# A change to a kernel

A Trainium2 kernel in Tile. Each change is traced through the code before it is run; then its result is given, and at the end why.

## The inputs

From the reference program:

~~~python
D_MODEL = 1024
BATCH = 1
SEQ = 1024
DEPTH = 1
GRID_W = 64
D_MIX = D_MODEL
D_CONV = D_MIX // 2
D_ATTN = D_MIX - D_CONV
HEAD_DIM = 64
N_HEADS = D_ATTN // HEAD_DIM
CONV_WIDTH = 31
NA_ROWS = 8
NA_COLS = 16
D_FF = -(-8 * D_MODEL // (3 * 256)) * 256
D_IN = 2 * D_CONV + 3 * D_ATTN
EPS = 1e-6
kernel_name = "hybrid_conformer_conv_neighbourhood_attn_block"
_drawn_inputs = setup_inputs
def setup_inputs(seed: int = 0) -> dict:
    key = jax.random.key(seed)
    ks = jax.random.split(key, 16)
    f32 = jnp.float32
    n = lambda k, shape, s: (jax.random.normal(k, shape, f32) * s).astype(f32)
    return {
        "x": n(ks[0], (BATCH, SEQ, D_MODEL), 1.0),
        "norm1_g": 1.0 + n(ks[1], (DEPTH, D_MODEL), 0.02),
        "w_in": n(ks[2], (DEPTH, D_MODEL, D_IN), D_MODEL ** -0.5),
        "q_norm_g": 1.0 + n(ks[3], (DEPTH, HEAD_DIM), 0.02),
        "k_norm_g": 1.0 + n(ks[4], (DEPTH, HEAD_DIM), 0.02),
        "rpb": n(ks[5], (DEPTH, N_HEADS, 2 * NA_ROWS - 1, 2 * NA_COLS - 1), 0.1),
        "dw_kernel": n(ks[6], (DEPTH, CONV_WIDTH, D_CONV), CONV_WIDTH ** -0.5),
        "dw_bias": n(ks[7], (DEPTH, D_CONV), 0.02),
        "conv_ln_g": 1.0 + n(ks[8], (DEPTH, D_CONV), 0.02),
        "conv_ln_b": n(ks[9], (DEPTH, D_CONV), 0.02),
        "w_out": n(ks[10], (DEPTH, D_MIX, D_MODEL), D_MIX ** -0.5),
        "norm2_g": 1.0 + n(ks[11], (DEPTH, D_MODEL), 0.02),
        "w_gate": n(ks[12], (DEPTH, D_MODEL, D_FF), D_MODEL ** -0.5),
        "w_up": n(ks[13], (DEPTH, D_MODEL, D_FF), D_MODEL ** -0.5),
        "w_down": n(ks[14], (DEPTH, D_FF, D_MODEL), D_FF ** -0.5),
    }
def setup_inputs(seed=0):
    import zlib
    import numpy as np
    out = dict(_drawn_inputs(seed))
    spreads = {}
    factors = {'norm1_g': 5.151,
     'q_norm_g': 8.0,
     'k_norm_g': 8.0,
     'rpb': 5.783,
     'dw_bias': 11.391,
     'conv_ln_g': 19.796,
     'conv_ln_b': 19.197,
     'norm2_g': 4.093}
    for name, (base, spread) in spreads.items():
        noise = np.random.default_rng([zlib.crc32(name.encode()), seed]).standard_normal(out[name].shape)
        drawn = base * np.exp(spread * noise) if base else spread * noise
        out[name] = __import__('jax').numpy.asarray(drawn.astype(out[name].dtype))
    for name, factor in factors.items():
        out[name] = (out[name] * factor).astype(out[name].dtype)
    return out
~~~

## The kernel

This version passes the check below. Parts that the changes do not touch are left out, as marked.

~~~python
import numpy as np
import concourse.bass as bass
import concourse.tile as tile
from concourse import bacc, bass_utils, mybir
F32 = mybir.dt.float32
F32R = mybir.dt.float32r
AF = mybir.ActivationFunctionType
OP = mybir.AluOpType
PSUM = bass.MemoryType.PSUM
P = 128
D = 1024
S = 1024
KB = D // P
DC = 512
NH = 8
HD = 64
CW = 31
FF = 2816
FB = FF // P
EPS = 1e-6
NEG = -1e30
GW = 64
AR = (11, 12)
SIDE = (16, 17, 18, 19, 20, 21, 22)
WIN = ((0, 23), (8, 31), (24, 31), (40, 24))
NCOL = (23, 31, 24)
def layout(v):
    f = {k: np.asarray(a)[0] for k, a in v.items()}
    w_in = f["w_in"]
    ag = w_in[:, :2 * DC].reshape(KB, P, 8, P).transpose(2, 1, 0, 3)
    qkv = w_in[:, 2 * DC:].reshape(4, 2, P, 3, 512).transpose(3, 0, 2, 1, 4)
    gu = np.stack([f["w_gate"], f["w_up"]]).reshape(2, KB, P, FB, P).transpose(3, 0, 2, 1, 4)
    wd = f["w_down"].reshape(FB, P, D)
    par = np.concatenate([
        f["norm1_g"].reshape(KB, P).T,
        f["dw_kernel"].reshape(CW, 4, P).transpose(2, 1, 0).reshape(P, 4 * CW),
        f["dw_bias"].reshape(4, P).T,
        f["conv_ln_g"].reshape(4, P).T,
        f["conv_ln_b"].reshape(4, P).T,
        np.concatenate([f["q_norm_g"]] * 2)[:, None],
        np.concatenate([f["k_norm_g"]] * 2)[:, None],
        f["norm2_g"].reshape(KB, P).T,
    ], axis=1)
    xt = f["x"].T.reshape(4, 2, P, 2, 512).transpose(3, 0, 2, 1, 4)
    out = {
        "x": f["x"],
        "xp": f["x"].reshape(2, 8, 4, 16, D).transpose(4, 0, 2, 3, 1).reshape(KB, P, S),
        "xt": xt,
        "xa": np.concatenate([xt[0, 0, :, 0, :256], f["norm1_g"][:2 * P].reshape(2, P).T], axis=1),
        "ag": ag.reshape(8, P, KB * P),
        "qkv": qkv.reshape(3, 4, P, 1024),
        "wo": f["w_out"],
        "gu": gu.reshape(FB, 2, P, KB * P),
        "wd": wd,
        "rpb": f["rpb"],
        "par": par,
    }
    return {k: np.ascontiguousarray(a) for k, a in out.items()}
def body(tc, a):
    from contextlib import ExitStack
    with ExitStack() as ctx:
        build(ctx, tc, a)
def build(ctx, tc, a):
    nc = tc.nc
    pe, act, dve, pool = nc.tensor, nc.scalar, nc.vector, nc.gpsimd
    sb = ctx.enter_context(tc.tile_pool(name="sb", bufs=1))
    ps = ctx.enter_context(tc.tile_pool(name="ps", bufs=1, space=PSUM))
    ctx.enter_context(tc.manual_schedule())
    dr = ctx.enter_context(tc.tile_pool(name="dr", bufs=1, space=bass.MemoryType.DRAM))
    def T(tag, shape, bufs, name, dt=F32):
        return sb.tile(shape, dt, tag=tag, bufs=bufs, name=name)
    def G(name, dt=F32):
        return T("G", [P, 1024], 21, name, dt)
    def R(name):
        return T("R", [P, 1024], 4, name)
    def H(name, dt=F32):
        return T("H", [P, 4096], 7, name, dt)
    def ST(name, dt=F32):
        return T("st", [P, 512], 5, name, dt)
    def SM(name, n=8):
        return T("sm", [P, 8], 12, name)[:, :n]
    def mm(name):
        return ps.tile([P, 512], F32, tag="mm", bufs=4, name=name)
    def tp(name):
        return ps.tile([P, 512], F32, tag="tp", bufs=2, name=name)
    def cv(name):
        return ps.tile([P, 1024], F32, tag="cv", bufs=1, name=name)
    def split(hi, lo, src, sub=(pool,)):
        act.copy(hi, src)
        n = src.shape[-1] // len(sub)
        for i, eng in enumerate(sub):
            sl = slice(i * n, (i + 1) * n)
            eng.tensor_tensor(*[w[..., sl] for w in (lo, src, hi.bitcast(F32))], OP.subtract)
    def mac(acc, l, r, start, stop):
        (lh, ll), (rh, rl) = l, r
        pe.matmul(acc, lh, rh, start=start, stop=False, skip_group_check=True)
        pe.matmul(acc, lh, rl, start=False, stop=False, skip_group_check=True)
        pe.matmul(acc, ll, rh, start=False, stop=stop, skip_group_check=True)
    def lr(w):
        return w[:, :512], w[:, 512:]
    woven = []
    def weave():
        if woven:
            woven.pop(0)()
    def unravel():
        while woven:
            weave()
    chunks, raws = [], {}
    pos = [0, 0]
    def want(src, name, dst, sub=(pool,)):
        chunks.append((src, name, dst, sub))
    def issue():
        if pos[0] < len(chunks):
            src, name, _, _ = chunks[pos[0]]
            if pos[0] not in raws:
                raws[pos[0]] = R(name + "r")
            d = raws[pos[0]]
            if len(src.shape) == 3:
                d = d.rearrange("p (k m) -> p k m", k=src.shape[1])
            sl = slice(512 if name == "wk0" else 0, None)
            nc.sync.dma_start(d[:, sl], src[:, sl])
            pos[0] += 1
    def take(n=1, ahead=True):
        for _ in range(n):
            i = pos[1]
            while pos[0] <= i:
                issue()
            _, _, dst, sub = chunks[i]
            hi, lo = dst()
            split(hi, lo, raws.pop(i), sub)
            pos[1] += 1
            if ahead and pos[0] < i + 4:
                issue()
    def take_parts(jobs, n=4, sub=pool):
        i = pos[1]
        hi, lo = chunks[i][2]()
        w = 1024 // n
        def part(o):
            sl = slice(o, o + w)
            split(hi[:, sl], lo[:, sl], raws[i][:, sl], (sub,))
            if o + w == 1024:
                raws.pop(i)
                issue()
        pos[1] += 1
        jobs.extend(lambda o=o: part(o) for o in range(0, 1024, w))
    def g_pair(name, into):
        def dst():
            hl = (G(name + "h", F32R), G(name + "l", F32R))
            into.append(hl)
            return hl
        return dst
    def quad(name, into):
        held, n = [], [0]
        def dst():
            if not held:
                held.append(H(name, F32R))
            o = n[0] * 2048
            n[0] += 1
            hl = (held[0][:, o:o + 1024], held[0][:, o + 1024:o + 2048])
            into.append(hl)
            return hl
        return dst
    wn = {n: [] for n in range(3)}
    wag = {(i, c): [] for i in range(2) for c in range(4)}
    wkq, w0q = quad("wkq", wn[1]), quad("w0q", wn[0])
    for k2 in range(4):
        want(a["qkv"][1, k2], f"wk{k2}", wkq if k2 < 2 else g_pair(f"wk{k2}", wn[1]), (dve, pool))
    for c in range(4):
        for i in (1, 0):
            want(a["ag"][4 * i + c], f"ag{i}{c}", g_pair(f"ag{i}{c}", wag[i, c]))
    for n in (0, 2):
        for k2 in range(4):
            want(a["qkv"][n, k2], f"w{n}{k2}", w0q if n == 0 and k2 < 2 else g_pair(f"w{n}{k2}", wn[n]))
    wo, woq = {}, []
    def wo_dst(d, k0):
        def dst():
            if (d, k0 // 4) == (1, 1):
                if not woq:
                    woq.append(H(f"wo{d}{k0}", F32R))
                o = k0 % 4 * 1024
                hl = (woq[0][:, o:o + 1024], woq[0][:, o + 1024:o + 2048])
            else:
                hl = (G(f"wo{d}{k0}h", F32R), G(f"wo{d}{k0}l", F32R))
            for j in range(2):
                wo[d, k0 + j] = [w[:, j * 512:(j + 1) * 512] for w in hl]
            return hl
        return dst
    for d in range(2):
        for k0 in (4, 6, 0, 2):
            want(a["wo"][k0 * P:(k0 + 2) * P, d * 512:(d + 1) * 512].rearrange("(k p) m -> p k m", p=P),
                 f"wo{d}{k0}", wo_dst(d, k0), (pool,) * 4 if d == 0 and k0 < 4 else (dve,) if d == 1 else (pool,))
    hT = [[H(f"hT{h}{w}", F32R).rearrange("p (k s) -> p k s", s=512) for w in range(2)] for h in range(2)]
    x_t, xr = {}, {}
    FIRST, SECOND, ALL = slice(0, 256), slice(256, 512), slice(0, 512)
    def load_x(t):
        x_t[t] = G(f"x{t}")
        nc.sync.dma_start(x_t[t], a["x"][t * P:(t + 1) * P, :])
    def load_xt(h, kp, sl):
        if (h, kp) not in xr:
            xr[h, kp] = G(f"xt{h}{kp}").rearrange("p (k s) -> p k s", s=512)
        ks = slice(1, 2) if (h, kp, sl) == (0, 0, FIRST) else slice(0, 2)
        nc.sync.dma_start(xr[h, kp][:, ks, sl], a["xt"][h, kp][:, ks, sl])
# ... lines 203 to 225 left out
    act.activation(warm, eps, AF.Sqrt)
    pool.memset(ones, 1.0)
    run_up = tp("up")
    for _ in range(9):
        pe.matmul(run_up[:, :P], ones, ones, start=True, stop=True)
    pool.affine_select(ident, ones, pattern=[[-1, P]], compare_op=OP.is_equal, fill=0.0,
                       base=0, channel_multiplier=1)
    qgs = T("qgs", [P, 1], 1, "qgs")
    t1 = [dr.tile([NH, 16, 15, ncol], F32, name=f"t1{ty}") for ty, ncol in enumerate(NCOL)]
    tf = {(rh, ty): dr.tile([16, 8, NH, AR[rh] * NCOL[ty]], F32, name=f"tf{rh}{ty}")
          for rh in range(2) for ty in range(3)}
    def rstd_of(ss, scale, name):
        n = ss.shape[-1]
        sd = SM(name + "d", n)
        act.activation(sd, ss, AF.Sqrt, bias=eps, scale=scale)
        r = SM(name + "r", n)
        dve.reciprocal(r, sd)
        return r
    r1 = T("r1", [P, 8], 1, "r1")
    def h_split(h, k, sl):
        src, g = xr[h, k // 2][:, k % 2, sl], g1[:, k:k + 1]
        if (h, sl) == (0, FIRST) and k < 2:
            g = xa[:, 256 + k:257 + k]
            if k == 0:
                src = xa[:, :256]
        hi, lo = [w[:, k, sl] for w in hT[h]]
        act.activation(hi, src, AF.Copy, scale=g)
        dve.scalar_tensor_tensor(lo, src, g, hi.bitcast(F32), OP.mult, OP.subtract)
    def bn_sum(t, ss=None):
        st, mv = T("bn", [P, 2, 6], 2, f"sb{t}"), SM(f"sv{t}", 2)
        ss = SM(f"s1{t}", 1) if ss is None else ss
        for i in range(2):
            dve.bn_stats(st[:, i], x_t[t][:, i * 512:(i + 1) * 512])
        dve.bn_aggr(mv, st)
        dve.scalar_tensor_tensor(ss, mv[:, 0:1], mv[:, 0:1], mv[:, 1:2], OP.mult, OP.add)
        return ss, 1.0
    def sq_sum(t, ss=None):
        ss = SM(f"s1{t}", 1) if ss is None else ss
        act.activation(cv(f"j{t}"), x_t[t], AF.Square, accum_out=ss)
        return ss, 1.0 / D
    def stats1(t):
        root1(t, *(bn_sum if t % 2 else sq_sum)(t))
    def root1(t, ss, scale):
        n = ss.shape[-1]
        sd = SM(f"sd1{t}", n)
        act.activation(sd, ss, AF.Sqrt, bias=eps, scale=scale)
        dve.reciprocal(r1[:, t:t + n], sd)
    rb = []
    def r_rows(h):
        if not rb:
            rb.append(G("rb"))
        pt = tp(f"rb{h}")
        for i in range(4):
            pe.transpose(pt[:, i * P:(i + 1) * P], r1[:, 4 * h + i:4 * h + i + 1].to_broadcast([P, P]), ident)
        dve.tensor_copy(rb[0][:, h * 512:(h + 1) * 512], pt)
    def nat(n, t, bank=mm):
        z = bank(f"z{n}{t}")
        h, o = divmod(t * P, 512)
        for k in range(KB):
            mac(z, [q[:, k, o:o + P] for q in hT[h]],
                [q[:, (k % 2) * 512:(k % 2) * 512 + 512] for q in wn[n][k // 2]], k == 0, k == KB - 1)
            weave()
        return z
    u = []
    def span(t):
        lo, hi = max(0, 15 - t), min(S, S + 15 - t)
        return slice(lo, hi), slice(lo + t - 15, hi + t - 15)
    cs, cr = [], []
    def channel_sum(c):
        if c == 1:
            cs.append(G("cs"))
        if c > 0:
            pool.tensor_tensor(cs[0], u[0][0] if c == 1 else cs[0], u[c][0], OP.add)
    def sum_split(h):
        if h == 0:
            cr.extend([G("crh", F32R), G("crl", F32R), ST("onesr", F32R)[:, :P]])
            dve.tensor_scalar(cr[2], ident, 0.0, 1.0, op0=OP.mult, op1=OP.add)
        split(*[w[:, h * 512:(h + 1) * 512] for w in cr[:2] + cs])
    def conv_taps():
        for c in range(4):
            while len(u) <= c or not u[c][1]:
                yield False
            uc = u[c][0]
            acc = cv(f"cv{c}")
# ... lines 310 to 323 left out
    def side_taps():
        for c in range(4):
# ... lines 326 to 328 left out
            pa = G(f"pa{c}")
            aside.append([pa, False])
            for n, t in enumerate(SIDE):
                o, i = span(t)
                if n == 0:
                    pool.memset(pa[:, S - 1:], 0.0)
                    act.activation(pa[:, o], uc[:, i], AF.Copy, scale=dwk[:, c, t:t + 1])
                else:
                    pr = G(f"pr{c}{t}")
                    act.activation(pr[:, o], uc[:, i], AF.Copy, scale=dwk[:, c, t:t + 1])
                    pool.tensor_tensor(pa[:, o], pa[:, o], pr[:, o], OP.add)
                aside[c][1] = n == len(SIDE) - 1
                yield
    sides = side_taps()
    def side():
        next(sides, None)
    conv = conv_taps()
    def pump(n):
        for _ in range(n):
            if not next(conv, False):
                return
    qT, kT = H("qT").rearrange("p (c s) -> p c s", s=S), H("kT").rearrange("p (c s) -> p c s", s=S)
    def head_sq(n, t, z):
        sq, ss = ST(f"sq{n}{t}"), SM(f"s{n}{t}")
        r = r1[:, t:t + 1]
        if n == 1 and t < 4:
            act.activation(sq, z, AF.Square, scale=r)
            dve.tensor_reduce(ss, sq.rearrange("p (h d) -> p h d", d=HD), mybir.AxisListType.X, OP.add)
        else:
            for h in range(NH):
                act.activation(sq[:, h * HD:(h + 1) * HD], z[:, h * HD:(h + 1) * HD], AF.Square, scale=r,
                               accum_out=ss[:, h:h + 1])
        sd = SM(f"d{n}{t}")
        act.activation(sd, ss, AF.Sqrt, bias=eps, scale=1.0 / HD)
        return sd
    def head_scale(n, t, z, sd):
        r = SM(f"r{n}{t}")
        dve.reciprocal(r, sd)
        zn = ST(f"zn{n}{t}")
        dve.scalar_tensor_tensor(zn.rearrange("p (h d) -> p h d", d=HD), z.rearrange("p (h d) -> p h d", d=HD),
                                 r1[:, t:t + 1], r[:, :, None].to_broadcast([P, NH, HD]), OP.mult, OP.mult)
        return zn
    def head_T(n, t, zn):
        pt = tp(f"zt{n}{t}")
        for c in range(4):
            pe.transpose(pt[:, c * P:(c + 1) * P], zn[:, c * P:(c + 1) * P], ident)
        if n == 0:
            q5 = qT.rearrange("p c (h b j i) -> p c h b j i", h=2, b=4, j=16)
            p5 = pt.rearrange("p (c i b j) -> p c i b j", c=4, i=2, j=16)
            for i in range(2):
                act.activation(q5[:, :, t // 4, :, :, 2 * (t % 4) + i], p5[:, :, i], AF.Copy, scale=qgs)
        else:
            act.activation(kT[:, :, t * P:(t + 1) * P], pt.rearrange("p (c s) -> p c s", s=P), AF.Copy, scale=kg)
    vd = dr.tile([S, 512], F32, name="vd")
    def value_out(t, z):
        vs = ST(f"vs{t}")
        act.activation(vs, z, AF.Copy, scale=r1[:, t:t + 1])
        nc.scalar.dma_start(vd[t * P:(t + 1) * P, :], vs)
    pend = []
    def step(post=None, n_taps=4):
        todo = pend[:]
        pend.clear()
        if post is not None:
            pend.append(post)
        behind()
        for f in todo:
            f(n_taps)
        if not todo:
            pump(n_taps)
        side()
    def head_post(n, t, z, lag=7):
        def f(n_taps):
            sd = head_sq(n, t, z)
            pump(2 + {(1, 5): 3, (0, 1): 2}.get((n, t), 0))
            zn = head_scale(n, t, z, sd)
            pump(1)
            woven.extend([lambda: None] * lag)
            woven.append(lambda: head_T(n, t, zn))
        return f
    def glu_step(c, h, part, accs, extra=None):
# ... lines 409 to 415 left out
        def gate(n_taps):
            sg = accs["sg"] = ST(f"sg{c}{h}")
            row = rb[0][:, h * 512:(h + 1) * 512]
            dve.tensor_tensor(sg, acc, row, OP.mult)
            act.activation(sg, sg, AF.Sigmoid)
            pump(2 if (c, h) == (1, 0) else 1)
            dve.tensor_tensor(sg, sg, row, OP.mult)
            pump(n_taps - 2)
        def val(n_taps):
            if h == 0:
                u.append([G(f"u{c}"), False])
            dve.tensor_tensor(u[c][0][:, h * 512:(h + 1) * 512], acc, accs["sg"], OP.mult)
            u[c][1] = h == 1
            pump(3)
        step((gate, val)[part])
    aside_dma = []
    zd = dr.tile([4, 2, 512], F32, name="zd")
    def bias_tables():
        neg = G("neg")
        pool.memset(neg, NEG)
        zero = ST("zero")[:8]
        pool.memset(zero, 0.0)
        nc.sync.dma_start(zd.rearrange("p g d -> (p g) d"), zero)
        def fill1(ty):
            n = 15 * NCOL[ty]
            nc.sync.dma_start(t1[ty].rearrange("h j u b -> (h j) (u b)"), neg[:, :n])
        def fill2(rh, ty):
            n = (3 if ty != 1 else 2) * AR[rh] * NCOL[ty]
            for o in range(0, NH * AR[rh] * NCOL[ty], n):
                w = min(n, NH * AR[rh] * NCOL[ty] - o)
                nc.sync.dma_start(tf[rh, ty].rearrange("j i h c -> (j i) (h c)")[:, o:o + w], neg[:, :w])
        def run(ty, j):
            b0, shift = ((max(j - 8, 0), 15), (j, 7), (min(j, 8), 7))[ty]
            o = b0 - j + shift
            nc.sync.dma_start(t1[ty][:, j, :, b0:b0 + 16], a["rpb"][:, :, o:o + 16])
        def rows_of(rh, ty, i):
            ncol = NCOL[ty]
            a0 = max(i - 4, 0) if rh == 0 else min(i, 4)
            u0 = a0 - i + (7 if rh == 0 else 3)
            nc.sync.dma_start(tf[rh, ty][:, i, :, a0 * ncol:(a0 + 8) * ncol],
                              t1[ty][:, :, u0:u0 + 8, :].rearrange("h j u b -> j h (u b)"))
# ... lines 457 to 465 left out
    def behind(n=6):
        for _ in range(n):
            if aside_dma:
                aside_dma.pop(0)()
    def project(n, t, post):
        z = nat(n, t)
        step(post(n, t, z))
    zs = [mm(f"z1{t}") for t in range(4)]
    def four(kp, js, ts):
        for j, t in ((j, t) for j in js for t in ts):
            k = 2 * kp + j
            mac(zs[t], [q[:, k, t * P:(t + 1) * P] for q in hT[0]],
                [q[:, j * 512:(j + 1) * 512] for q in wn[1][kp]], k == 0, k == KB - 1)
    def first_two(j):
        for part in range(2):
            for t in range(2):
                hi, lo = [q[:, j, t * P:(t + 1) * P] for q in hT[0]]
                wh, wl = [q[:, j * 512:(j + 1) * 512] for q in wn[1][0]]
                if part == 0:
                    pe.matmul(zs[t], hi, wh, start=j == 0, stop=False, skip_group_check=True)
                    pe.matmul(zs[t], lo, wh, start=False, stop=False, skip_group_check=True)
                else:
                    pe.matmul(zs[t], hi, wl, start=False, stop=False, skip_group_check=True)
    for kp in range(4):
        parts = []
# ... lines 491 to 506 left out
    dve.tensor_scalar(qgs, qg, HD ** -0.5, None, op0=OP.mult)
    take(1, False)
    ss = SM("s123", 2)
    stats1(0)
# ... lines 511 to 556 left out
    def table(rh, ty):
        n = AR[rh] * NCOL[ty]
        src = tf[rh, ty].rearrange("j i h c -> (j i) (h c)")
        if rh == 0 and ty == 0:
            parts = [(G(f"tab{k}")[:, :4 * n], 4 * k) for k in range(2)]
        else:
            parts = [(H(f"tab{rh}{ty}")[:, :NH * n], 0)]
        heads = []
        for w, h0 in parts:
            nc.sync.dma_start(w, src[:, h0 * n:h0 * n + w.shape[-1]])
            heads += [w[:, o:o + n] for o in range(0, w.shape[-1], n)]
        return heads
    vwt, vw = {}, {}
    def value_rows(w, at_, g, src, n):
        m = n if n % 8 == 0 else 16
        for o in range(0, n, m):
            e = min(n, o + m)
            nc.sync.dma_start(w[at_ + o:at_ + e, g, :], src[o:e])
    def whole(n):
        return -(-n // 32) * 32
# ... lines 577 to 589 left out
    def load_first():
        c0, ncol = WIN[0]
        w = vwt["first"] = G("vwf").rearrange("p (g d) -> p g d", d=512)
        for r in range(AR[0]):
            for g in range(2):
                a0, a1 = max(r * ncol, g * P), min((r + 1) * ncol, g * P + P)
                if a0 < a1:
                    t = r * GW + c0 + a0 - r * ncol
                    value_rows(w, a0 - g * P, g, vd[t:t + a1 - a0, :], a1 - a0)
        n = AR[0] * ncol - P
        nc.sync.dma_start(w[n:whole(n), 1, :], zd[:whole(n) - n, 0, :])
# ... lines 601 to 603 left out
    at = []
    def width(s_):
        rh, cb = order[s_]
        return AR[rh] * WIN[cb][1]
    def groups(s_):
        n, m = width(s_), P if s_ == 0 else 4 * WIN[order[s_][1]][1]
        return [slice(o, min(o + m, n)) for o in range(0, n, m)]
# ... lines 611 to 623 left out
    def score_max(i, hh, s):
        s_, hp = divmod(i, 4)
        rh, cb = order[s_]
        if i not in es:
# ... lines 628 to 631 left out
            if n < end:
                pool.memset(et[i][:, :, n:end], 0.0)
            sums[i] = SM(f"rs{i}", 2)
        mx[i, hh] = SM(f"mx{i}{hh}", 1)
        dve.tensor_tensor_reduce(out=es[i][:, hh], in0=s[hh], in1=tab[rh, cb][2 * hp + hh], scale=-1.0,
                                 scalar=3.0e38, op0=OP.add, op1=OP.min, accum_out=mx[i, hh])
    def score_exp(i, hh):
        e = es[i][:, hh]
        act.activation(e, e, AF.Exp, bias=mx.pop((i, hh)), scale=-1.0, accum_out=sums[i][:, hh:hh + 1])
    def both(i, s):
        for hh in range(2):
            score_max(i, hh, s)
            score_exp(i, hh)
    def score_norm(i):
        rs = sums.pop(i)
        dve.reciprocal(rs, rs)
        for hh in range(2):
            pool.tensor_scalar(es[i][:, hh], es[i][:, hh], rs[:, hh:hh + 1], 1.0, op0=OP.mult, op1=OP.mult)
    def flip(i):
        if i % 2 == 0:
            cvs[i] = cv(f"p{i}")
        pp[i] = lr(cvs[i]) if i % 2 == 0 else [mm(f"p{i}{hh}") for hh in range(2)]
        for hh, pt in enumerate(pp[i]):
            gs = groups(i // 4)
            m = whole(gs[0].stop)
            for g, k in enumerate(gs):
                pe.transpose(pt[:m, g * P:(g + 1) * P], et[i][:, hh, k.start:k.start + m], ident)
    def flip_out(i, hh=None):
        gs = groups(i // 4)
        m, n = whole(gs[0].stop), len(gs) * P
        w = et[i][:m, :, :n]
        pTs[i] = [w[:, h].rearrange("p (n q) -> p n q", q=P) for h in range(2)]
        if hh is None:
            dve.tensor_copy(w, cvs[i].rearrange("p (h n) -> p h n", h=2)[:m, :, :n])
        else:
            act.copy(w[:, hh], pp[i][hh][:m, :n])
    def weigh(i):
        s_, hp = divmod(i, 4)
# ... lines 670 to 680 left out
    def half(name):
        w = H(name, F32R).rearrange("p (w k s) -> p w k s", w=2, s=512)
        return w[:, 0], w[:, 1]
    def at_of(s_):
        rh, cb = order[s_]
        return [w[:, :, cb * P:cb * P + P] for w in at[rh]]
    def evac_hi(s_):
        if not at:
            at.extend(half(f"at{h}") for h in range(2))
        act.copy(at_of(s_)[0], os_[s_])
    def evac_lo(s_):
        hi, lo = at_of(s_)
        dve.tensor_tensor(lo, os_[s_], hi.bitcast(F32), OP.subtract)
    def value(t):
        z = nat(2, t, mm if t < 6 else tp)
        step(lambda n_taps: (value_out(t, z), pump(n_taps)))
    jobs = []
    def load_window(cb):
        load_vw(cb, 0, 1)
        load_vw(cb, 2, 3)
# ... lines 701 to 723 left out
    def second():
        both(2, score_mm(2))
        score_norm(2)
# ... lines 727 to 733 left out
    xd = dr.tile([KB, P, S], F32, name="xd")
    cm, xT, acc = [], {}, {}
    OUTER, INNER = "outer", "inner"
    def cols(w, sel):
        if sel == OUTER:
            return w.rearrange("p (b q) -> p b q", b=4)[:, 0:4:3]
        return w[:, P:3 * P] if sel == INNER else w
    def proj(m, h, ks, sel=None, every=1):
        out = cols(acc[m, h], sel)
        for n, k in enumerate(ks):
            r = [cols(w[:, k % 4], sel) for w in (cm if k < 4 else at)[h]]
            mac(out, [w[:, m % 4 * P:m % 4 * P + P] for w in wo[m // 4, k]], r, k == 4 and sel != INNER, k == 3)
            if n % every == every - 1:
                weave()
    cw = {}
    def of(c, h):
        return u[c][0][:, h * 512:(h + 1) * 512]
    def conv_mean(h):
        cw["m", h] = tp(f"mr{h}")
        for n, w in enumerate(cr[:2]):
            pe.matmul(cw["m", h], cr[2], w[:, h * 512:(h + 1) * 512], start=n == 0, stop=n == 1)
    def conv_dev(h):
        sq = []
        for c in range(4):
            w = of(c, h)
            dve.scalar_tensor_tensor(w, cw["m", h], -1.0 / 512, w, OP.mult, OP.add)
            sq.append(ST(f"sd{h}{c}"))
            act.activation(sq[c], w, AF.Square)
            if c == 1:
                pool.tensor_tensor(sq[0], sq[0], sq[1], OP.add)
        dve.tensor_tensor(sq[2], sq[2], sq[3], OP.add)
        dve.tensor_tensor(sq[0], sq[0], sq[2], OP.add)
        cw["s", h] = sq[0]
    def conv_var(h):
        if h == 0:
            cw["r", 0], pt = lr(cv("vr0"))
        else:
            pt = tp("vs1")
        for t in range(4):
            pe.matmul(pt[:, t:t + 1], cw["s", h][:, t * P:(t + 1) * P], one, start=True, stop=True)
        sd, cw["v", h] = SM(f"cd{h}", 4), SM(f"cv{h}", 4)
        act.activation(sd, pt[:, :4], AF.Sqrt, bias=eps, scale=1.0 / 512)
        dve.reciprocal(cw["v", h], sd)
    def conv_rows(h):
        if h == 1:
            cw["r", 1] = tp("vr1")
        for t in range(4):
            pe.transpose(cw["r", h][:, t * P:(t + 1) * P], cw["v", h][:, t:t + 1].to_broadcast([P, P]), ident)
    def conv_norm(h, c):
        dve.tensor_tensor(of(c, h), of(c, h), cw["r", h], OP.mult)
    def conv_silu(h, c):
        w = of(c, h)
        act.activation(w, w, AF.Silu, bias=lnb[:, c:c + 1], scale=lng[:, c:c + 1])
        hi, lo = [q[:, c].rearrange("p (b j i) -> p b j i", b=4, j=16) for q in cm[h]]
        split(hi, lo, w.rearrange("p (i b j) -> p b j i", b=4, j=16), (dve,))
    def load_xT(m):
        xT[m] = G(f"xT{m}")
        nc.sync.dma_start(xT[m], a["xp"][m])
    def resid(m, h):
        w = xT[m][:, h * 512:(h + 1) * 512]
        dve.tensor_tensor(w, acc[m, h], w, OP.add)
        nc.sync.dma_start(xd[m][:, h * 512:(h + 1) * 512], w)
    def fill(m, *ks):
        if not acc:
            act.activation(warm, eps, AF.Sqrt)
        if (m, 0) not in acc:
            acc[m, 0] = mm(f"pj{m}0")
        proj(m, 0, ks, OUTER)
# ... lines 802 to 858 left out
    slots = {0: lambda: (weigh(31), evac_hi(7), evac_lo(7)), 2: lambda: (conv_mean(1), conv_dev(1)),
             6: lambda: conv_var(0), 9: lambda: (conv_rows(0), [conv_norm(0, c) for c in range(4)]),
             11: lambda: conv_var(1), 15: lambda: (conv_rows(1), act.activation(warm, eps, AF.Silu)),
             16: lambda: (conv_silu(0, 0), conv_norm(1, 0))}
    woven.extend(slots.get(n, lambda: None) for n in range(17))
    ATTN, CONV = (4, 5, 6, 7), (0, 1, 2, 3)
# ... lines 865 to 894 left out
    ssum, rn, rows = {}, {}, {}
    def square(m, h, eng=pool):
        sq = ST(f"sq2{m}{h}")
        act.activation(sq, xT[m][:, h * 512:(h + 1) * 512], AF.Square)
        if h not in ssum:
            ssum[h] = sq
        else:
            eng.tensor_tensor(ssum[h], ssum[h], sq, OP.add)
    def token_sums(h):
        pt = tp(f"ss{h}")
        for t in range(4):
            pe.matmul(pt[:, t:t + 1], ssum[h][:, t * P:(t + 1) * P], one, start=True, stop=True)
        sd, rn[h] = SM(f"r2{h}d", 4), SM(f"r2{h}r", 4)
        act.activation(sd, pt[:, :4], AF.Sqrt, bias=eps, scale=1.0 / D)
        dve.reciprocal(rn[h], sd)
    def token_rows(h):
        rows[h] = tp(f"rw{h}")
        for t in range(4):
            pe.transpose(rows[h][:, t * P:(t + 1) * P], rn[h][:, t:t + 1].to_broadcast([P, P]), ident)
    def norm2(k, h):
        w = xT[k][:, h * 512:(h + 1) * 512]
        dve.scalar_tensor_tensor(w, w, g2[:, k:k + 1], rows[h], OP.mult, OP.mult)
    HK, QF = KB // 2, FB // 2
    raw_gu, top, tsum = {}, {}, {}
    def load_gu(i, j):
        if i < FB:
            raw_gu[i, j] = R(f"gu{i}{j}")
            nc.sync.dma_start(raw_gu[i, j], a["gu"][ms[i], j])
    tqs = {}
    def tq_slot(name, q, dt=F32):
        if name not in tqs:
            tqs[name] = H(name, dt)
        return tqs[name][:, q * 1024:(q + 1) * 1024]
    ON_POOL = {("S3", 2), ("S3", 3), ("A22", 1), ("S4", 3), (3, 2), (3, 4),
               (0, "m4"), (0, "m5"), (1, "m4"), (1, "m6")}
    ON_DVE = {(3, "m3"), (3, "m7")}
    def t_sums(i, ns):
        (b11, b21), (b12, b22) = lr(raw_gu[i, 0]), lr(raw_gu[i, 1])
        for n in ns:
            if n in (1, 3):
                if i > 1:
                    tsum[i, n // 2] = G(f"ts{i}{n}")
                else:
                    tsum[i, n // 2] = tq_slot("tqa", 2 * i + n // 2)
            o = lr(tsum[i, (n - 1) // 2])[(n - 1) % 2]
            l, r = ((b12, b11), (b22, lr(tsum[i, 0])[0]), (b22, b12), (b21, lr(tsum[i, 0])[1]))[n - 1]
            (pool if (i, n) in ON_POOL else dve).tensor_tensor(o, l, r, OP.subtract)
    ORDER = ("m1", "m6", "m7", "m2", "m5", "m4", "m3")
    ms = [m + h * QF for m in range(QF) for h in range(2)]
    products = [(i, p) for i0 in (0, 2) for p in ("m1", "m2") for i in (i0, i0 + 1)]
    products += [(i, p) for p in ("m7", "m4", "m6", "m5", "m3") for i in range(2)]
    PARTS = {"m1": {-7: ("P1", "P6"), -5: ("P2", "P5", "P7"), -3: ("P3", "P4")},
             "m2": {-1: ("P1", "P6"), 0: ("P2", "P5", "P7"), 2: ("P3", "P4")}}
    FIRST_I = {"m1": 4, "m2": 6}
# ... lines 949 to 955 left out
                parts_at.setdefault(n0 + o, []).append((m, i, g))
    LEAD = {"load": 2, "P1": -2, "P6": -2, "P7": -2, "P4": -1}
    EARLY = [(i, p) for i0, ps_ in ((0, ("m1", "m2", "m7", "m4", "m6", "m5")), (2, ("m1", "m2")), (0, ("m3",))) for p in ps_
             for i in (i0, i0 + 1)]
    tasks = [(EARLY.index(ip) if ip in EARLY else n, ip) for n, ip in enumerate(products)]
    for n, gs in parts_at.items():
        for m, i, g in gs:
            tasks += [(n - LEAD[q] - 0.5, (m, i, q)) for q in (("load",) if "P1" in g else ()) + g if q in LEAD]
    tasks.sort(key=lambda w: w[0])
    quad, raw4, sum4 = {}, {}, {}
    def prep_part(m, i, p):
        j, o = (m, i), 512 * (m == "m2")
        if p == "load":
            raw4[j] = G(f"qr{i}{m}")
            for b in range(2):
                nc.sync.dma_start(raw4[j][:, b * 512:(b + 1) * 512], a["gu"][ms[i + b], 0][:, o:o + 512])
            return
        w = raw4[j]
        w11, w12, w21, w22 = [w[:, o:o + 256] for o in range(0, 1024, 256)]
        if p == "P1":
            quad[j, 0] = lr(G(f"qa{i}{m}", F32R))
            split(*quad[j, 0], w[:, :512], (pool,))
        elif p == "P6":
            sum4[j] = G(f"qs{i}{m}")
            s1, s2, s3, s4 = [sum4[j][:, o:o + 256] for o in range(0, 1024, 256)]
            for o, l, r, op in ((s1, w21, w22, OP.add), (s2, s1, w11, OP.subtract),
                                (s3, w11, w21, OP.subtract), (s4, w12, s2, OP.subtract)):
                dve.tensor_tensor(o, l, r, op)
            quad[j, 1] = lr(G(f"qb{i}{m}", F32R))
            split(*quad[j, 1], sum4[j][:, :512], (pool,))
        elif p == "P7":
            quad[j, 2] = lr(G(f"qc{i}{m}", F32R))
            split(*quad[j, 2], sum4[j][:, 512:], (pool,))
        else:
            t = ST(f"qd{i}{m}", F32R)
            quad[j, 3] = t[:, :256], t[:, 256:]
            split(*quad[j, 3], w22, (pool,))
    tok_raw, tok4, tmp4, pair_sl = {}, {}, {}, [None]
    TOK_AT = {1: (0, 0), 2: (1, 1), 3: (0, 1), 4: (1, 0)}
    def quarter_of(m, q):
        k, c = divmod(q, 2)
        k = 2 * k + HK * (m == "m2")
        return [w[:, k:k + 2, c * 256:c * 256 + 256] for w in h2]
    def tok_sum(m, n):
        g, c = TOK_AT[n]
        if (m, g) not in tok_raw:
            tok_raw[m, g] = G(f"qt{m}{g}").rearrange("p (c k s) -> p c k s", c=2, s=256)
        for k in range(2):
            x11, x12, x21, x22 = [xT[2 * q + k + HK * (m == "m2")][:, e:e + 256] for q in range(2) for e in (0, 256)]
            s1, s2 = [tok_raw[m, TOK_AT[w][0]][:, TOK_AT[w][1], k] if (m, TOK_AT[w][0]) in tok_raw else None for w in (1, 2)]
            l, r = {1: (x12, x11), 3: (x22, x12), 2: (x22, s1), 4: (x21, s2)}[n]
            dve.tensor_tensor(tok_raw[m, g][:, c, k], l, r, OP.subtract)
    def tok_split(m, n):
        g, c = TOK_AT[n]
        if n == 4:
            tok4[m, n] = quarter_of(m, 1)
        else:
            t = G(f"qT{n}{m}", F32R).rearrange("p (w k s) -> p w k s", w=2, s=256)
            tok4[m, n] = [t[:, 0], t[:, 1]]
        split(*tok4[m, n], tok_raw[m, g][:, c], (pool,))
    TOK = {17: [(tok_split, "m1", 2)], 18: [(tok_split, "m1", 1)], 19: [(tok_split, "m1", 3)], 21: [(tok_split, "m1", 4)],
           31: [(tok_split, "m2", 3)], 33: [(tok_split, "m2", 1)], 34: [(tok_split, "m2", 2)], 37: [(tok_split, "m2", 4)]}
    def part(m, i, p):
        j = (m, i)
        if p == "P1":
            tmp4[j] = ST(f"qu{i}{m}"), {}
        t, banks = tmp4[j]
        w = {"P1": 0, "P2": 0, "P6": 1, "P5": 1, "P3": 1}.get(p, 2)
        if p in ("P1", "P6", "P7"):
            banks[w] = (tp if w == 2 else mm)(f"q{i}{w}{m}")
        acc = banks[w][:, :256]
        q, h = {"P1": (0, 0), "P2": (0, 1), "P5": (1, 0), "P6": (1, 1), "P7": (2, 0), "P3": (2, 1), "P4": (3, 0)}[p]
        l = [w[:, h * 256:h * 256 + 256] for w in quad[j, q]]
        n = {"P5": 1, "P6": 2, "P7": 3, "P4": 4}.get(p)
        r = tok4[m, n] if n else quarter_of(m, {"P1": 0, "P2": 2, "P3": 3}[p])
        for k in range(2):
            mac(acc, [w[:, k * P:(k + 1) * P] for w in l], [w[:, k] for w in r],
                k == 0 and p in ("P1", "P6", "P7"), k == 1)
        c1, u = t[:, :256], t[:, 256:]
        if p == "P2":
            if m == "m1":
                gt[i], gt[i + 1] = G(f"g{i}"), G(f"g{i + 1}")
            else:
                sl[i], sl[i + 1] = lr(cv(f"sl{i}"))
        to = gt if m == "m1" else sl
        o = {"P2": lambda: to[i][:, :256], "P3": lambda: to[i][:, 256:512], "P4": lambda: to[i + 1][:, :256],
             "P5": lambda: to[i + 1][:, 256:512], "P7": lambda: to[i + 1][:, 256:512], "P1": lambda: c1,
             "P6": lambda: u}[p]()
        r = gt[i + 1][:, 768:] if m == "m2" else o
        if p in ("P1", "P2"):
            act.copy(o, acc)
        else:
            dve.tensor_tensor(r if p == "P5" else o, acc, {"P4": u, "P7": r}.get(p, c1), OP.add)
        if m == "m2" and p in ("P3", "P4"):
            b = i + (p == "P4")
            dve.tensor_tensor(sl[b], sl[b], gt[b][:, :512], OP.add)
            act.activation(sl[b], sl[b], AF.Silu)
    def prep(n=1, upto=None):
        while tasks and (n > 0 if upto is None else tasks[0][0] <= upto):
            n -= 1
            job = tasks.pop(0)[1]
            if len(job) == 3:
                prep_part(*job)
                continue
            i, p = job
            if i > 1 and p in ("m6", "m7"):
                t_sums(i, (1, 2) if p == "m6" else (3, 4))
            b = {"m1": (0, 0), "m2": (0, 1), "m3": (1, 1)}.get(p)
            m = {"m5": 0, "m6": 1, "m7": 2, "m4": 3}.get(p)
            src = lr(raw_gu[i, b[0]])[b[1]] if b else lr(tsum[i, m // 2])[m % 2]
            if i < 4 and p in ("m1", "m2"):
                top[i, p] = lr(tq_slot(("tqb", "tqc")[i // 2], i % 2 + 2 * (p == "m2"), F32R))
            else:
                top[i, p] = lr(G(f"t{i}{p}", F32R))
            on_dve = (i < 2 and (i, p) not in ON_POOL) or (i, p) in ON_DVE
            split(*top[i, p], src, (dve,) if on_dve else (pool,))
            if p == ("m7" if i in (2, 3) or parted(i, "m2") else "m2"):
                load_gu(i + 2, 0)
            if p == "m3":
                load_gu(i + 2, 1)
    sop = {}
    h2 = [H(f"h2{w}", F32R).rearrange("p (k s) -> p k s", s=512) for w in range(2)]
    def block(r, k):
        return xT[k % HK + HK * (r[1] == "2")][:, 512 * (r[0] == "2"):512 * (r[0] == "2") + 512]
    def left(n, k, what):
        sub = pool if (n, k) in ON_POOL else dve
        if n not in sop:
            q = H(n, F32R).rearrange("p (w k s) -> p w k s", w=2, s=512)
            sop[n] = [[q[:, h, i] for i in range(HK)] for h in range(2)]
        o, l, r, op = {"S3": ("21", "11", "21", OP.subtract), "A22": ("22", "22", "22", None),
                       "S2": ("22", "22", "21", OP.subtract), "S1": ("21", "22", "11", OP.add),
                       "S4": ("22", "12", "22", OP.subtract)}[n]
        if op is not None and "sum" in what:
            dve.tensor_tensor(block(o, k), block(l, k), block(r, k), op)
        hi, lo = sop[n][0][k], sop[n][1][k]
        if "split" in what:
            split(hi, lo, block(o, k), (sub,))
        if "cast" in what:
            act.copy(hi, block(o, k))
        if what == "sub":
            sub.tensor_tensor(lo, block(o, k), hi.bitcast(F32), OP.subtract)
    def lefts(n, first=None, upto=HK):
        for k in range(HK + 1):
            if k < HK:
                first(k) if first else left(n, k, "sum")
            if 0 < k <= upto:
                left(n, k - 1, "split")
    def h2_one(k):
        norm2(k, 0)
        split(h2[0][:, k], h2[1][:, k], xT[k][:, :512])
    for i, j in ((0, 0), (0, 1), (1, 0), (1, 1)):
        load_gu(i, j)
    units = [(m, 0) for m in range(4, KB)] + [(m, 1) for m in range(KB)]
    for m in range(4):
        square(m, 0)
    beside = {(1, 1): [lambda: token_sums(0)], (1, 3): [lambda: token_rows(0)],
              (0, 1): [lambda: t_sums(0, (1, 2))], (0, 3): [lambda: t_sums(0, (3, 4))],
              (2, 1): [lambda: t_sums(1, (1, 2))], (3, 1): [lambda: t_sums(1, (3, 4))]}
    for kb, at_ in enumerate(((2, 0), (2, 3), (2, 6), (3, 1), (3, 4), (3, 7), (4, 3), (4, 7))):
        beside.setdefault(at_, []).append(lambda kb=kb: h2_one(kb))
    for m, h in units:
        part_ = CONV if (m, h) in acc else ATTN + CONV
        for n in range(KB):
            woven.append(lambda fs=beside.get((m, n), ()) if h else (): [f() for f in fs])
        if (m, h) not in acc:
            acc[m, h] = mm(f"pj{m}{h}")
        proj(m, h, part_)
        unravel()
        if (m, h) == (0, 1):
            continue
        for q in (0, 1) if (m, h) == (1, 1) else (m,):
            resid(q, h)
            square(q, h, pool if m < 7 else dve)
        if h == 1 and m in (1, 2, 3, 4, 5, 6):
            prep(2)
    sop["A11"], sop["A12"] = ([[w[:, o + k] for k in range(HK)] for w in h2] for o in (0, HK))
    sd = dr.tile([QF, P, 7 * 512], F32, name="sd")
    LEFT = {"m1": "A11", "m2": "A12", "m3": "S4", "m4": "A22", "m5": "S1", "m6": "S2", "m7": "S3"}
    gt, bank, sl, u2, late = {}, {}, {}, {}, []
    def product(i, p):
        w = {"m1": "A", "m2": "A", "m7": "D", "m4": "D"}.get(p, "B")
        alone = p == "m2" and parted(i, "m1")
        first = p in ("m1", "m6", "m7") or alone
        if alone:
            if i % 2 == 0:
                pair_sl[0] = lr(cv(f"A{i}"))
            bank[i, w] = pair_sl[0][i % 2]
        elif first:
            bank[i, w] = (tp if w == "D" and i > 1 else mm)(f"{w}{i}")
        acc, (th, tl), s = bank[i, w], top.pop((i, p)), sop[LEFT[p]]
        for k in range(HK):
            mac(acc, [q[:, k * P:(k + 1) * P] for q in (th, tl)], [s[h][k] for h in range(2)],
                k == 0 and first, k == HK - 1)
            weave()
        return acc
    def gate2(i, acc):
        dve.tensor_tensor(acc, acc, u2[i], OP.add)
        act.activation(acc, acc, AF.Silu)
    def up2(i, r, acc):
        dve.tensor_tensor(r, acc, r, OP.mult)
        keep(i, 1, r)
    def evac(i, p, acc):
        if p == "m1":
            gt[i] = G(f"g{i}")
        l, r = lr(gt[i])
        if p == "m1":
            act.copy(l, acc)
        elif p == "m6":
            u2[i] = ST(f"u2{i}")
            dve.tensor_tensor(u2[i], acc, l, OP.add)
            if i < 2:
                gate2(i, bank[i, "D"])
        elif p == "m2":
            sl[i] = ST(f"sl{i}") if i < 4 else acc
            if parted(i, "m1"):
                dve.tensor_tensor(acc, acc, l, OP.add)
            act.activation(sl[i], acc, AF.Silu)
        elif p in ("m5", "m7"):
            dve.tensor_tensor(r, acc, l if p == "m7" else r, OP.add)
            if i < 2 and p == "m5":
                up2(i, r, bank[i, "D"])
        elif p == "m3":
            dve.tensor_tensor(l, acc, l, OP.add)
            dve.tensor_tensor(l, sl[i], l, OP.mult)
            keep(i, 0, l)
        elif i > 1:
            gate2(i, acc)
            late.append(lambda: up2(i, r, acc))
    kept = {}
    def keep(i, j, w):
        k, h = divmod(i, 2)
# ... lines 1187 to 1195 left out
            def f(n):
                o, x, y, op = ((s1, g21, g22, OP.add), (s2, s1, g11, OP.subtract),
                               (s3, g11, g21, OP.subtract), (s4, g12, s2, OP.subtract))[n]
                dve.tensor_tensor(o, x, y, op)
                if n in (1, 3):
                    nc.sync.dma_start(sd[k][:, n // 2 * 1024:n // 2 * 1024 + 1024], q[n // 2])
            extra.extend(lambda n=n: f(n) for n in range(4))
    seen, extra = set(), []
    SEQ = ("m1", "m2", "m6", "m5", "m7", "m3", "m4")
    COL = {"m1": 4, "m2": 5, "m6": 1, "m5": 0, "m7": 2, "m3": 3, "m4": 6}
    items = [(p, k) for p in SEQ for k in range(QF)]
    wd, sraw, blk, t2, ops, om = {}, {}, {}, {}, {}, {}
    def load_wd(k, h):
        if k not in wd:
            if k < 18:
                wd[k] = G(f"wd{k}")
            else:
                if k == 18:
                    om["wd"] = H("wdh")
                wd[k] = om["wd"][:, (k - 18) * 1024:(k - 17) * 1024]
        nc.sync.dma_start(wd[k][:, h * 512:(h + 1) * 512], a["wd"][k, :, h * 512:(h + 1) * 512])
# ... lines 1217 to 1231 left out
    def t2_at(k):
        if 0 not in t2:
            t2[0] = H("t2")
        return (t2[0] if k < 8 else om["m1"])[:, k % 8 * 512:k % 8 * 512 + 512]
    def prep_item(n):
# ... lines 1237 to 1250 left out
        if p == "m4":
            dve.tensor_tensor(w2[:, :512], w2[:, :512], t2_at(k), OP.subtract)
        src = {"m1": lambda: w1[:, :512], "m2": lambda: w2[:, :512], "m3": lambda: w2[:, 512:],
               "m4": lambda: w2[:, :512], "m5": lambda: w1[:, :512], "m7": lambda: w1[:, 512:],
               "m6": lambda: t2_at(k)}[p]()
        split(q[:, 0], q[:, 1], lr(sraw[n // 2])[n % 2], (dve,))
        split(q[:, 2], q[:, 3], src, (dve,))
        ops[n] = q
    n_prep = [0]
    def prep_items(n):
        for _ in range(n):
            prep_item(n_prep[0])
            n_prep[0] += 1
    after = {1: lambda: (act.activation(warm, eps, AF.Silu), [norm2(k, 1) for k in range(HK)], lefts("S3", upto=2)),
             3: lambda: [left("S3", k, "split") for k in (2, 3)],
             4: lambda: lefts("A22", first=lambda k: norm2(k + HK, 1)),
             5: lambda: lefts("S2"),
             6: lambda: [left("S1", k, "sum cast") for k in range(HK)],
             7: lambda: left("S1", 0, "sub"),
             8: lambda: [left("S1", k, "sub") for k in (1, 2)],
             9: lambda: (left("S1", 3, "sub"), prep(), [tok_sum("m1", w) for w in (1, 2)]),
             10: lambda: (prep(), [left("S4", k, "sum cast") for k in range(HK)]),
             11: lambda: [left("S4", k, "sub") for k in (0, 1)],
             12: lambda: ([left("S4", k, "sub") for k in (2, 3)], prep(), tok_sum("m1", 3)),
             15: lambda: tok_sum("m1", 4),
             18: lambda: [tok_sum("m2", w) for w in (1, 3)],
             19: lambda: [tok_sum("m2", w) for w in (2, 4)]}
    prep(4)
    for n, (i, p) in enumerate(products):
        if n == 1:
            woven.extend([lambda: token_sums(1), lambda: None, lambda: None, lambda: token_rows(1)])
        pacc = product(i, p)
        evac(i, p, pacc)
        if n in after:
            after[n]()
        if late and p != "m4":
            late.pop(0)()
        due = extra and p in ("m2", "m5", "m7", "m6", "m3")[:5 if parted(i, "m2") else 4]
        if due and not parted(i, "m1"):
            extra.pop(0)()
        for m, i0, g in parts_at.get(n, ()):
            for q in g:
                part(m, i0, q)
        if n > 11:
            prep(upto=n + (4 if n > 14 else 6))
        if due and parted(i, "m1"):
            extra.pop(0)()
        for f, *w in TOK.get(n, ()):
            f(*w)
        if i == FB - 1 and p == "m7":
            for q in range(4):
                load_item(q)
        if i == FB - 1 and p in ("m5", "m4", "m3"):
            prep_items(1 + (p == "m5"))
    while late:
        late.pop(0)()
    while extra:
        extra.pop(0)()
    GA = [mm(f"A{t}d") for t in range(4)]
    GB = [tp("B0d"), tp("B1d"), *lr(cv("B2d"))]
    res = {}
    def load_res(p, t):
        tok, d = {"m2": (0, 0), "m3": (0, 1), "m4": (1, 0), "m7": (1, 1)}[p]
        res[p, t] = ST(f"res{p}{t}")
        nc.sync.dma_start(res[p, t], xd[4 * d + t][:, tok * 512:(tok + 1) * 512])
    def store(p, t, w, queue=None, o=0):
        tok, d = {"m2": (0, 0), "m3": (0, 1), "m4": (1, 0), "m7": (1, 1)}[p]
        o += tok * 512
        (queue or (nc.scalar if p == "m4" else nc.sync)).dma_start(a["out"][4 * d + t][:, o:o + w.shape[-1]], w)
    def quarter(w, o, t):
        return w[:, o + t * 512:o + t * 512 + 512]
    def finish(p, t):
        acc = (GA if p in ("m1", "m2", "m7", "m4") else GB)[t]
        if p == "m1":
            if t == 0:
                om["m1"] = H("om1")
            (dve.tensor_copy, act.copy)[t % 2](quarter(om["m1"], 2048, t), acc)
        elif p == "m2":
            dve.tensor_tensor(res[p, t], acc, res[p, t], OP.add)
            store(p, t, res[p, t])
        elif p == "m6":
            if t == 0:
                om["u"] = H("ou")
            dve.tensor_tensor(quarter(om["u"], 0, t), acc, quarter(om["m1"], 2048, t), OP.add)
        elif p == "m5":
            dve.tensor_tensor(quarter(om["u"], 2048, t), acc, quarter(om["m1"], 2048, t), OP.add)
        else:
            w = {"m7": quarter(om["u"], 2048, t), "m3": quarter(om["m1"], 2048, t), "m4": quarter(om["u"], 0, t)}[p]
            dve.tensor_tensor(w, acc, w, OP.add)
            if (p, t) != (SEQ[-1], 3):
                store(p, t, w)
    def add_res(p, t):
        w = {"m7": quarter(om["u"], 2048, t), "m3": quarter(om["m1"], 2048, t), "m4": quarter(om["u"], 0, t)}[p]
        pool.tensor_tensor(w, w, res[p, t], OP.add)
    def down(n, t):
        p, k = items[n]
        acc, q = (GA if p in ("m1", "m2", "m7", "m4") else GB)[t], ops[n]
        mac(acc, [q[:, 2 + h, t * P:(t + 1) * P] for h in range(2)], [q[:, h] for h in range(2)],
            k == 0 and p in ("m1", "m6", "m7"), k == QF - 1)
    for s, p in enumerate(SEQ):
        for k in range(QF - 2):
            n = s * QF + k
            for t in range(4):
                down(n, t)
            prep_items(1)
            if p == "m2" and k < 4:
                load_res(p, k)
            for q, at_, k0 in (("m7", "m7", 0), ("m4", "m7", 4), ("m3", "m3", 0)):
                if p == at_ and 0 <= k - k0 < 4:
                    load_res(q, k - k0)
                if p == at_ and 0 <= k - k0 - 2 < 4:
                    add_res(q, k - k0 - 2)
        for ts in ((0,), (1,), (2,)) if p == SEQ[-1] else ((0,), (1,), (2, 3)):
            for t in ts:
                for k in (QF - 2, QF - 1):
                    down(s * QF + k, t)
            for t in ts:
                finish(p, t)
            if 1 in ts or 3 in ts:
                prep_items(1)
            if p == "m7" and 0 in ts:
                add_res("m4", 3)
            if p == SEQ[-1] and 1 in ts:
                finish(p, 3)
    for half in range(2):
        acc, part_ = GB[half][:, :256], slice(half * 256, half * 256 + 256)
        for k in (QF - 2, QF - 1):
            q = ops[(len(SEQ) - 1) * QF + k]
            mac(acc, [q[:, 2 + h, 3 * P:] for h in range(2)], [q[:, h, part_] for h in range(2)], k == QF - 2, k == QF - 1)
        w = quarter(om["u"], 0, 3)[:, part_]
        dve.tensor_tensor(w, acc, w, OP.add)
        store(SEQ[-1], 3, w, (nc.scalar, nc.sync)[half], half * 256)
def kernel(**inputs):
    arrays = layout(inputs)
    nc = bacc.Bacc("TRN2", target_bir_lowering=False, num_devices=1, dynamic_dma_scratch_size=64)
    aps, ins = {}, {}
    for k, v in arrays.items():
        ins[f"in_{k}"] = v
        aps[k] = nc.dram_tensor(f"in_{k}", v.shape, mybir.dt.from_np(v.dtype), kind="ExternalInput").ap()
    aps["out"] = nc.dram_tensor("out_0_dram", (KB, P, S), F32, kind="ExternalOutput").ap()
    with tile.TileContext(nc) as tc:
        body(tc, aps)
    r = bass_utils.run_bass_kernel_spmd(nc, [ins], core_ids=[0])
    out = r.results[0]["out_0_dram"].reshape(D, 2, 4, 16, 8)
    return np.ascontiguousarray(out.transpose(1, 4, 2, 3, 0)).reshape(1, S, D)
~~~

## The check

Each version is built for the chip and then run in the instruction-level simulator with its race detector on. The run must end, and the outputs must be finite and agree with the reference within bounds. A version can fail by a data race, a semaphore race, a deadlock, NaN or inf, wrong values, a read of memory that it has not written, or a refusal by the build. The simulator fills memory that was never written with NaN and refuses most reads of bytes that still belong to an earlier tile. Tile gives a tile its slot at its first write; tiles of one tag take their slots in the order in which the code first writes them, while other ready work may be reordered; a deadlock over slots is found when the kernel is built. The race detector takes semaphore waits and drains, with what follows from them, as order. Queue order serves between TensorE's matmuls and transposes, except in the row-tile case below; on another engine it does not order a compute instruction's write after an earlier compute instruction's read, whatever the distance. It also counts as data races, when nothing orders them, two engines on one PSUM bank and 32-partition quadrant, reads included; two matmuls from different row tiles of one tiling mode into one bank and quadrant; and two Pool instructions in which different Q7 cores both read or both write the same 16 partitions, the cores being counted from each operand's start partition. A wait on an engine's compute instruction covers its earlier compute instructions. Most reads of SBUF or PSUM bytes last written under another tensor's name are refused, padding included.

## Change 1, to the kernel above

~~~diff
--- before.py
+++ after.py
@@ -76,7 +76,7 @@
     def H(name, dt=F32):
         return T("H", [P, 4096], 7, name, dt)
     def ST(name, dt=F32):
-        return T("st", [P, 512], 5, name, dt)
+        return T("st", [P, 512], 4, name, dt)
     def SM(name, n=8):
         return T("sm", [P, 8], 12, name)[:, :n]
     def mm(name):
@@ -1068,7 +1068,13 @@
             else:
                 top[i, p] = lr(G(f"t{i}{p}", F32R))
             on_dve = (i < 2 and (i, p) not in ON_POOL) or (i, p) in ON_DVE
-            split(*top[i, p], src, (dve,) if on_dve else (pool,))
+            if p == "m3" and i > 7:
+                hi, lo = top[i, p]
+                act.copy(hi, src)
+                act.activation(lo, src, AF.Copy, scale=-1.0)
+                nc.gpsimd.dma_start(lo.bitcast(F32), a["gu"][ms[i], 1][:, 512:], accum_op=OP.add)
+            else:
+                split(*top[i, p], src, (dve,) if on_dve else (pool,))
             if p == ("m7" if i in (2, 3) or parted(i, "m2") else "m2"):
                 load_gu(i + 2, 0)
             if p == "m3":
@@ -1382,7 +1388,7 @@
         store(SEQ[-1], 3, w, (nc.scalar, nc.sync)[half], half * 256)
 def kernel(**inputs):
     arrays = layout(inputs)
-    nc = bacc.Bacc("TRN2", target_bir_lowering=False, num_devices=1, dynamic_dma_scratch_size=64)
+    nc = bacc.Bacc("TRN2", target_bir_lowering=False, num_devices=1, dynamic_dma_scratch_size=512)
     aps, ins = {}, {}
     for k, v in arrays.items():
         ins[f"in_{k}"] = v
~~~

### Trace

1. The hunks, in order.
- `ST`: tag "st", [128, 512] fp32, 2 KiB per partition, goes from 5 slots to 4.
- `prep`: for `p == "m3" and i > 7`, `split` is replaced by `act.copy(hi, src)`, `act.activation(lo, src, AF.Copy, scale=-1.0)` and a GpSimd DMA with `accum_op=OP.add` from `a["gu"][ms[i], 1][:, 512:]` into `lo.bitcast(F32)`. It touches the "G" tile `t{i}m3` and the "R" tile `raw_gu[i, 1]`.
- `kernel`: `dynamic_dma_scratch_size` goes from 64 to 512.

2. Do four "st" slots suffice in `conv_dev`? `sum_split(0)` takes `ST("onesr", F32R)` as `cr[2]`, and `conv_mean(h)` reads it for both h. `conv_dev(h)` makes `sd{h}0` to `sd{h}3`. `sq[1]` is free after the Pool add at c = 1, before `sq[2]` is written. `sq[2]` and `sq[3]` must both live until `dve.tensor_tensor(sq[2], sq[2], sq[3], OP.add)`, and `sq[0]` stays as `cw["s", h]` until `conv_var(h)`. One call therefore peaks at 3 slots: sd0, sd2, sd3.

3. Both halves by the `slots` table. Slot 2 runs `conv_mean(1), conv_dev(1)`, slot 6 runs `conv_var(0)`, slot 11 runs `conv_var(1)`. `conv_var(0)` reads `cw["s", 0]`, so `conv_dev(0)` is traced before slot 6. The call to `conv_dev(0)` is left out.
- If it comes before slot 2, `onesr` is still held for `conv_mean(1)`: onesr, sd00, sd02, sd03 make 4, which fits with nothing spare.
- At slot 2 `onesr` is freed by the two matmuls of `conv_mean(1)`. Then sd00, sd10, sd12, sd13 make 4. At c = 1 the set is sd00, sd10, sd11, which is 3.
- The count is exactly 4, so it fits only if no other "st" tile lives there. That depends on lines left out.

4. Does the projection loop fit? `ssum[0]` is `sq200` and lives until `token_sums(0)` at `(1, 1)`. `ssum[1]` is `sq201`, first written after unit (1, 1). With one transient `sq` the peak is 3.

5. The first products. The list starts (0,m1), (1,m1), (0,m2), (1,m2), (2,m1), (3,m1), (2,m2), (3,m2), then m7, m4, m6, m5, m3 for i = 0, 1.
- `evac` takes `sl[i] = ST(f"sl{i}") if i < 4 else acc` at m2, so `sl0` is written at n = 2, `sl1` at n = 3, `sl2` at n = 6 and `sl3` at n = 7. `ssum[1]` was freed by `token_sums(1)`, woven at n = 1.
- The last reader of `sl[i]` is the m3 branch, `dve.tensor_tensor(l, sl[i], l, OP.mult)`. For i = 0 that is n = 16 and for i = 1 it is n = 17. For i = 2 and 3 no m3 stands among the 18 printed products, so it comes later.
- From n = 7 to n = 16 all four slots are held by `sl0` to `sl3`.

6. Is a fifth tile written in that span? n = 8, 9 are m7 and n = 10, 11 are m4, with no `ST` in `evac`. n = 12 is (0, m6): `u2[i] = ST(f"u2{i}")`, written by `dve.tensor_tensor(u2[i], acc, l, OP.add)`.
- With 5 slots `u20` takes the fifth. `gate2(0, bank[0, "D"])` reads it at once and frees it for `u21` at n = 13. The peak of 5 agrees with the constant of the passing code.
- With 4 slots the write of `u20` needs a release of one of `sl0` to `sl3`.

7. Can that release come first? The kernel is traced under `tc.manual_schedule()`, and the VectorE queue is strict FIFO, as the Trainium skill states in "PSUM — Partial Sum Buffer". In traced order the write of `u20` (n = 12) stands on VectorE ahead of the multiply that frees `sl0` (n = 16).
- Could the m3 work move ahead? For i = 0, m6, m5 and m3 share `bank[0, "B"]`, and only m6 is `first`. The m5 and m3 matmuls accumulate onto it after the m6 evacuation has read it, and that read is the instruction that writes `u20`. So the release of `sl0` depends on the write of `u20` through data.
- For `sl1` the chain runs through `u21`, which needs a slot of the same tag and is written after `u20`.
- For `sl2` and `sl3` it runs through `u22` and `u23`, later still.
- Every holder waits on a tile that has no slot. This is a cycle on any schedule, found when the kernel is built.

8. The new `prep` branch. Accumulation during a DMA is allowed only from the GpSimd queue, per the Trainium skill's "DMA: Bandwidth & Descriptors", and that queue is used.
- Source and destination view are both fp32, [128, 512], so there is no cast.
- `lo` is written by `act.activation` under the tile's own name before the DMA adds to it, and Tile orders the two.
- `src` is `lr(raw_gu[i, 1])[1]`, the same columns 512 to 1023 as the DMA source.
- The value is `src - round(src)`, where the rounding is that of a write to a float32r tile, the same as for `hi`. This equals the old low part.
- Whether the builder accepts an fp32 DMA write into a tile read as float32r, the Trainium skill does not say.

9. Scratch grows by 448 in the argument's unit. If that is bytes per partition, the 2048 bytes freed by the dropped slot cover it.

10. Weighing. The slot cycle of steps 5 to 7 follows from printed lines and holds on every schedule. A tight count in step 3 would be the same kind of failure. A refusal of the accumulating DMA is only possible and is not shown by any line. The forecast is a deadlock over the "st" slots at the write of `u20`, reported at build.

Verdict before the run: it deadlocks (chance of passing: 3 in 100).

### Result

The version deadlocked.

~~~text
DeadlockException: Deadlock detected!
Tile u20_4272 (needed by I-4273, InstTensorTensor from kernel.py::1171) is waiting for a slot of tag 'st' of pool 'sb' (bufs=4); all of that tag's slots are held by sl0_4063, sl1_4077, sl2_4151, sl3_4174.
If the tiles on a line above must be live at the same time, raise bufs= for their tag or give some of them another tag.
  line 1397, in kernel: with tile.TileContext(nc) as tc:
~~~

## Trying a fix

Steps 5 to 7 found this: `u20` waits on tag 'st' with bufs=4 while `sl0`, `sl1`, `sl2` and `sl3` hold every slot. Two holders must leave the tag. `sl2` and `sl3` fit the two `cv` banks, likely idle until `A4`, and this also frees slots for later `u2` and part tiles.

~~~diff
--- before.py
+++ after.py
@@ -1173,5 +1173,7 @@
                 gate2(i, bank[i, "D"])
         elif p == "m2":
-            sl[i] = ST(f"sl{i}") if i < 4 else acc
+            if i == 2:
+                pair_sl[0] = lr(cv("slp"))
+            sl[i] = ST(f"sl{i}") if i < 2 else pair_sl[0][i % 2] if i < 4 else acc
             if parted(i, "m1"):
                 dve.tensor_tensor(acc, acc, l, OP.add)
~~~

At `u20` the tag then holds only `sl0` and `sl1`, so three of four slots are used. The m3 multiply reads one PSUM operand, which VectorE allows. The `cv` tile must be released by (3, m3) before `A4` is written at (4, m2); the product order is partly left out but likely runs by `i`. A later fault hidden so far, above all in the accumulating DMA into a float32r tile, is the larger risk. Chance of passing: 62 in 100.

The patched version was refused by the build.

~~~text
DOES NOT COMPILE: [INTERNAL_ERROR] [NCC_INLA001] Unhandled exception with message: === BIR verification failed ===
Reason: Instruction output is consumed by FP32r matmult I-5558 but is not rounded to FP32r
Instruction: I-5440
Opcode: DMACopy
Instruction Source: (DMACopy: I-5440)Source Kernel "kernel:"File "kernel.py",line 1075
Output index: 0
Argument AP:
Access Pattern: [[1024,128],[1,512]]
Offset: 512
Memory Location: {t8m3_5437}@SB<0,189056>(128x4096)#Internal DebugInfo: <t8m3_5437||[128, 1024]>
[cut]
~~~

### A second try, on top of the first

The first try's slot fault is gone, and the build now refuses a second fault that it had hidden. The message says DMACopy I-5440, line 1075, feeds FP32r matmult I-5558 unrounded; its location is `t8m3_5437`, offset 512, which is `lo` for i = 8. The rest is cut. `act.activation(lo, src, AF.Copy, scale=-1.0)` rounds, but the DMA then adds through `lo.bitcast(F32)`, so the last writer stores plain fp32. The change's DMA line sets this off for every i > 7. A repair can sum in memory that no matmul reads and let an engine write `lo` rounded. `src` serves: `hi` has read it, the m6 and m7 preparations took their sums from it earlier, and `load_gu(i + 2, 1)` follows. Holding minus `hi` there keeps the old value.

~~~diff
--- before.py
+++ after.py
@@ -1072,6 +1072,7 @@
                 hi, lo = top[i, p]
                 act.copy(hi, src)
-                act.activation(lo, src, AF.Copy, scale=-1.0)
-                nc.gpsimd.dma_start(lo.bitcast(F32), a["gu"][ms[i], 1][:, 512:], accum_op=OP.add)
+                act.activation(src, hi.bitcast(F32), AF.Copy, scale=-1.0)
+                nc.gpsimd.dma_start(src, a["gu"][ms[i], 1][:, 512:], accum_op=OP.add)
+                act.copy(lo, src)
             else:
                 split(*top[i, p], src, (dve,) if on_dve else (pool,))
~~~

The matmul now reads only `hi` and `lo`, both written by ScalarE as float32r, while the DMA adds fp32 to fp32 in the raw tile. The low part is again the rounded source minus `hi`. No slot or byte is added. ScalarE waits for the DMA, and every wait points back in traced order, so no cycle should arise. What remains is the accumulating DMA itself, its 512-byte scratch and the simulator's run. Chance of passing: 80 in 100.

The patched version passed the check.

The run confirms the two patches together, in the simulator and not on a chip. They cure both faults and keep four "st" slots, the accumulating DMA and the scratch. Given up: ScalarE's queue waits for the DMA, and `lo` costs a further ScalarE pass. "Two holders must leave the tag" is false: one would free a slot for `u20`, then `u21`. That `cv` is idle and m3 is prepared last was guessed from left-out product order.

## Why change 1 failed

A tag needs as many slots as it has tiles that must be live at once. This follows from the code, and the build enforces it. Tag "st" peaks at 5 in the first products, and no holder can be released before the fifth tile is written. Before the change the fifth slot protected these lines: `u20` took it and `gate2` freed it for `u21`.

The second fault has its own rule, which the build's verification applies here: an engine's copy or subtraction, or a DMA from a kernel input, that writes an operand of an FP32r matmul must round it to FP32r. The old `split` met this, since an engine wrote both halves through float32r tiles. An fp32 DMA that adds into the operand does not, even where the ScalarE write before it rounded. The patch that passed forms the sum in an fp32 tile that no matmul reads and then lets ScalarE write the operand through its float32r tile.

On a chip. The build stops while the instructions are being ordered, so no program exists and nothing reaches a chip.

The trace in hindsight. The forecast was right about the first fault, and steps 5 to 7 decided it. Step 4 overcounts: `token_sums(0)` is woven into unit (1, 1) and reads `ssum[0]` for the last time before `ssum[1]` is first written, so the peak there is 2, not 3; the conclusion that the loop fits stands. Step 3 rested on left-out lines; the patched version passes with four slots, so they suffice there. In step 7 the chain for `sl2` and `sl3` rested on products whose lines are left out, so step 10 overstates when it says that the whole cycle follows from printed lines.

Step 8 saw the place of the second fault and left it open. Its sentence that the value equals the old low part leaves out that the old subtraction was itself written through a float32r tile, while the DMA's sum is not rounded. The first try's run settled it: the build refuses the DMA into `lo.bitcast(F32)`. Step 10 set that refusal aside as only possible; the deadlock merely came first. The space that step 9 left conditional is enough, as the patched version keeps the scratch of 512 and builds.

To carry over. When a change lowers `bufs` of a tag, list every tile of that tag with its first write and last read, and count the peak of tiles live at once. Where the peak exceeds the new `bufs`, test whether each holder's last reader depends on the tile that needs the extra slot, or is queued behind its first write. When a change gives a float32r matmul operand a new writer, check that this writer rounds too.
